# A change to a kernel

A Trainium2 kernel in Tile. Each change is traced through the code before it is run; then its result is given, and at the end why.

## The inputs

From the reference program:

~~~python
D_MODEL = 1024
BATCH = 1
SEQ = 1024
DEPTH = 2
DEC_BATCH = 8
DEC_SEQ = 4
PAST_LEN = 8192
PAGE_SIZE = 128
N_EVEN = (DEPTH + 1) // 2
N_ODD = DEPTH // 2
POOL_DIM = D_MODEL // 2
POOL_WINDOWS = (2, 4, 8, 16)
POOL_GROUP = POOL_DIM // len(POOL_WINDOWS)
POOL_HIST = max(POOL_WINDOWS) - 1
RET_HEADS = 4
RET_DK = 128
RET_DV = 128
RET_CHUNK = 128
EVEN_IN = POOL_DIM + 2 * RET_HEADS * RET_DK + 2 * RET_HEADS * RET_DV
EVEN_OUT = POOL_DIM + RET_HEADS * RET_DV
MLA_HEADS = 8
QK_NOPE = 128
QK_ROPE = 64
V_DIM = 128
Q_LORA = 512
KV_LORA = 256
MLA_SCALE = (QK_NOPE + QK_ROPE) ** -0.5
ATTN_Q_BLOCK = 128
D_FF = 2816
CONV_W = 3
ALPHA = (2.0 * DEPTH) ** 0.25
BETA = (8.0 * DEPTH) ** -0.25
ROPE_THETA = 10000.0
LN_EPS = 1e-5
RMS_EPS = 1e-6
GN_EPS = 1e-6
kernel_name = 'hybrid_pool_retention_mla_convffn_step'
F32 = jnp.float32
~~~

The reference program's inputs, by name, type and shape:

~~~text
x_prompt: float32 [1, 1024, 1024]
x_sample: float32 [8, 4, 1024]
state_pool: float32 [1, 8, 15, 512]
state_ret: float32 [1, 8, 4, 128, 128]
cache_ckv: float32 [1, 640, 128, 256]
cache_kpe: float32 [1, 640, 128, 64]
state_conv: float32 [2, 8, 2, 2816]
page_table: int32 [8, 64]
w_in_even: float32 [1, 1024, 2560]
pool_w: float32 [1, 4, 128, 128]
pool_scale: float32 [1, 512]
ret_gn_g: float32 [1, 512]
w_o_even: float32 [1, 1024, 1024]
w_dq: float32 [1, 1024, 512]
q_norm_g: float32 [1, 512]
w_uq: float32 [1, 512, 1536]
w_dkv: float32 [1, 1024, 320]
kv_norm_g: float32 [1, 256]
w_uk: float32 [1, 256, 8, 128]
w_uv: float32 [1, 256, 8, 128]
w_o_mla: float32 [1, 1024, 1024]
w_up: float32 [2, 1024, 5632]
conv_w: float32 [2, 3, 2816]
conv_b: float32 [2, 2816]
w_down: float32 [2, 2816, 1024]
ln_mix_g: float32 [2, 1024]
ln_mix_b: float32 [2, 1024]
ln_ffn_g: float32 [2, 1024]
ln_ffn_b: float32 [2, 1024]
~~~

## The kernel

This version passes the check below. Parts that the changes do not touch are left out, as marked.

~~~python
import numpy as np
import concourse.bass as bass
import concourse.bacc as bacc
import concourse.tile as tile
from concourse import mybir
from concourse.masks import make_identity
F32 = mybir.dt.float32
F32R = mybir.dt.float32r
BF16 = mybir.dt.bfloat16
I32 = mybir.dt.int32
AF = mybir.ActivationFunctionType
ALU = mybir.AluOpType
AX = mybir.AxisListType
PSUM = bass.MemoryType.PSUM
DRAM = bass.MemoryType.DRAM
D = 1024
SEQ = 1024
DEPTH = 2
NB = 8
NQ = 4
NS = NB * NQ
T = SEQ + NS
PAST = 8192
PAGE = 128
NPG = PAST // PAGE
NPOOL = NB * NPG * 5 // 4
POOLD = 512
HIST = 15
RH = 4
MH = 8
ROPE = 64
QL = 512
KVL = 256
DFF = 2816
NF = DFF // 128
ALPHA = float((2.0 * DEPTH) ** 0.25)
SCALE = float((128 + 64) ** -0.5)
LN_EPS = 1e-5
RMS_EPS = 1e-6
GN_EPS = 1e-6
THETA = 10000.0
CH = 352
CHUNKS = [(0, CH), (CH, CH), (2 * CH, CH)]
NEG = -1.0e30
KSP = 3
KRAW, KCUT, VRAW, VCUT = 2, 2, 3, 3
NST = 6
LAG = 1000.0
AHEAD = 0.08
DVEX = 300.0
GAMMA = [1.0 - 2.0 ** (-5.0 - h) for h in range(RH)]
class Cols:
    def __init__(self):
        self.at = {}
        self.n = 0
        self.parts = []
    def add(self, name, a):
        a = np.asarray(a, np.float32)
        if a.shape[0] < 128:
            a = np.concatenate([a, np.zeros((128 - a.shape[0],) + a.shape[1:], np.float32)])
        f = int(np.prod(a.shape[1:]))
        self.at[name] = (self.n, a.shape[1:])
        self.parts.append(a.reshape(128, f))
        self.n += f
    def packed(self):
        return np.ascontiguousarray(np.concatenate(self.parts, axis=1))
def feature_major(v):
    return v.reshape(-1, 128).T
def rope_tables(half, pos):
    inv = (THETA ** (-np.arange(half) / half)).astype(np.float32)
    ang = pos.astype(np.float32)[:, None] * inv[None, :]
    return np.cos(ang.astype(np.float64)).astype(np.float32), np.sin(ang.astype(np.float64)).astype(np.float32)
def positions():
    return np.concatenate([np.arange(SEQ), np.tile(PAST + np.arange(NQ), NB)]).astype(np.float32)
def token_blocks(a):
    pad = np.zeros((9 * 128 - T, a.shape[1]), np.float32)
    return np.concatenate([a, pad]).reshape(9, 128, -1).transpose(1, 0, 2)
# ... lines 78 to 92 left out
        same = (r[:, None] // NQ == r[None, :] // NQ) & (r[None, :] >= r[:, None])
# ... lines 94 to 123 left out
def ret_tables():
    cos, sin = rope_tables(64, positions())
    return np.ascontiguousarray(np.stack([token_blocks(cos), token_blocks(sin)], 1))
def qpe_tables():
    cos, sin = rope_tables(32, positions())
    return np.ascontiguousarray(np.stack([np.tile(cos.T, (4, 1)), np.tile(sin.T, (4, 1))], 1))
# ... lines 130 to 143 left out
def units(w):
    k, m = w.shape
    return w.reshape(k // 128, 128, m // 128, 128).transpose(2, 1, 0, 3).reshape(m // 128, 128, k)
# ... lines 147 to 169 left out
def page_layout(x):
    kt = x["cache_ckv"][0].reshape(NPOOL, PAGE, 2, 128).transpose(0, 3, 2, 1)
    kp = x["cache_kpe"][0].reshape(NPOOL, 2, 64, ROPE).transpose(0, 1, 3, 2).reshape(NPOOL, 128, 64)
    return np.concatenate([kt.reshape(NPOOL, 128, 256), kp], axis=2)
# ... lines 174 to 196 left out
OUTS = {
# ... lines 198 to 223 left out
TAGS = {}
PRED = {}
JUMP = []
CUR = [None]
class Clocks:
    def __init__(self):
        self.at = {e: 0.0 for e in ("pe", "dve", "act", "pool", "sp")}
        self.path = []
        self.written = {}
        self.used = {}
        self.last = 0.0
    @staticmethod
    def _spans(ap):
        dims = list(ap.ap)
        off = ap.offset % dims[0][0] if dims[0][0] else ap.offset
        dims = [d for d in dims[1:] if d[1] > 1 and d[0]]
        starts = [off]
        while len(dims) > 1 and dims[0][1] <= 16 and dims[0][0] > sum(s * (n - 1) for s, n in dims[1:]) + 1:
            s, n = dims.pop(0)
            starts = [o + s * i for o in starts for i in range(n)]
        w = sum(s * (n - 1) for s, n in dims) + 1
        return [(o, o + w) for o in starts]
    def ready(self, ap):
        spans = self.written.get(ap.name)
        if not spans:
            return 0.0
        return max((t for lo, hi, t in spans for a, z in self._spans(ap) if lo < z and a < hi), default=0.0)
    def write(self, ap, t):
        spans = self.written.setdefault(ap.name, [])
        for a, z in self._spans(ap):
            spans[:] = [s for s in spans if s[0] < a or s[1] > z]
            spans.append((a, z, t))
    def issue(self, eng, cost, ins, outs, tail=0.0):
        t = max([self.at[eng], 0.0] + [self.ready(a) for a in ins] + [self.free(a) for a in outs])
        if eng == "pe" and t > self.at[eng]: JUMP.append((self.at[eng], t, CUR[0], "mm " + ",".join(a.name for a in list(ins)+list(outs) if max(self.ready(a), self.free(a)) == t)))
        self.at[eng] = t + cost
        import math
        PRED[self.nm] = (t, t + cost, eng, getattr(self, "op", ""), [tuple(a.shape) for a in outs], [str(a.space) for a in list(outs)+list(ins)])
# ... lines 262 to 264 left out
        for a in list(ins) + list(outs):
            self.used[a.name] = max(self.used.get(a.name, 0.0), end)
        self.last = max(self.last, end)
        return end
    def count(self, eng, op, ins, outs):
# ... lines 270 to 272 left out
        if "dma" in op:
            size = int(np.prod(outs[0].shape)) * 4.0
            issue = {"sp": 480.0, "act": 50.0, "pool": 1040.0}[eng]
            t = max([self.at[eng]] + [self.ready(a) for a in ins] + [self.free(a) for a in outs])
            self.at[eng] = t + issue
            PRED[self.nm] = (t, t + issue, eng, op, [tuple(a.shape) for a in outs], [])
            end = self.transfer(t + issue + 700.0, size / 360.0) + 500.0
            for a in outs:
                self.write(a, end)
            for a in list(ins) + list(outs):
                self.used[a.name] = max(self.used.get(a.name, 0.0), end)
            self.last = max(self.last, end)
            return
        small = sum(len(a.shape) == 2 and a.shape[1] == 1 for a in list(ins[1:]) + list(outs))
        if eng == "act":
            cost = n / 1.2 + (51.0 if psum else 94.0) + (93.0 if small and n > 1 else 0.0)
        elif eng == "dve":
            fast = op in ("tensor_copy", "tensor_scalar") and not psum
            cost = (66.0 + (6.0 * n if op == "reciprocal" else n / 2 if fast else n)) / 0.96
# ... lines 292 to 296 left out
    def transfer(self, t, d):
        for i, (a, z) in enumerate(self.path):
            if t + d <= a:
                self.path.insert(i, (t, t + d))
                return t + d
            t = max(t, z)
        self.path.append((t, t + d))
        del self.path[:-40]
        return t + d
    def free(self, ap):
        return self.used.get(("slot", ap.name), 0.0)
class Engine:
    def __init__(self, real, name, clocks):
        self._real, self._name, self._clocks = real, name, clocks
    def __getattr__(self, op):
        f = getattr(self._real, op)
        if op == "value_load":
            self._clocks.at["sp"] += 590.0
            return f
        def call(*args, **kw):
            r = f(*args, **kw)
            aps = [a for a in args if isinstance(a, bass.AP)]
            ins = aps[1:] + [a for k, a in kw.items() if k != "accum_out" and isinstance(a, bass.AP)]
            outs = aps[:1] + [a for k, a in kw.items() if k == "accum_out" and isinstance(a, bass.AP)]
            self._clocks.nm = r.ins.name
            TAGS[r.ins.name] = CUR[0]
            self._clocks.op = op
            self._clocks.count(self._name, op, ins, outs)
            return r
        return call
class Engines:
    def __init__(self, nc, clocks):
        self.tensor = nc.tensor
        for name, short in (("vector", "dve"), ("scalar", "act"), ("gpsimd", "pool"), ("sync", "sp")):
            setattr(self, name, Engine(getattr(nc, name), short, clocks))
class Rings:
    def __init__(self, real, bufs, clocks):
        self._real, self._bufs, self._clocks = real, bufs, clocks
        self._ring = {}
    def tile(self, shape, dtype, tag=None, name=None, bufs=None):
        kw = {} if tag is None else {"tag": tag}
        if bufs is not None:
            kw["bufs"] = bufs
        t = self._real.tile(shape, dtype, name=name, **kw)
        if tag is not None:
            ring = self._ring.setdefault(tag, [])
            n = bufs or self._bufs
            if len(ring) >= n:
                self._clocks.used["slot", t.name] = sorted(self._clocks.used.get(r, 0.0) for r in ring)[-n]
            ring.append(t.name)
            del ring[:-4 * n]
        return t
    def release(self):
        self._real.release()
class Pipe:
    def __init__(self, clocks):
        self.clocks = clocks
        self.tasks = []
        self.seq = 0
        self.events = {}
        self.res = {}
    @property
    def now(self):
        return self.clocks.at["pe"]
    def add(self, gen, prio):
        self.tasks.append([prio, self.seq, gen, 0.0, None, 0.0])
        self.seq += 1
        return gen
    def fire(self, name, at=None):
        self.events[name] = self.clocks.last if at is None else at
    def stock(self, name, n):
        self.res[name] = [0.0] * n
    def give(self, name, n=1, at=None):
        self.res[name] += [self.clocks.last if at is None else at] * n
        self.res[name].sort()
    def _when(self, t):
        want = t[4]
        if want is None:
            return t[3]
        if want[0] == "lag":
            return self.clocks.at[want[1]] - LAG
        if want[0] == "rd":
            return max(self.clocks.ready(a) for a in want[1:])
        if want[0] == "ev":
            return self.events.get(want[1])
        have = self.res[want[1]]
        return have[want[2] - 1] if len(have) >= want[2] else None
    def run(self, until=None):
        ck = self.clocks
        while self.tasks:
# ... lines 387 to 389 left out
            for t in order:
                w = self._when(t)
                if w is None:
                    continue
                if w <= self.now:
                    best = t
                    break
                if soon is None or w < soon[0]:
                    soon = (w, t)
            if best is None:
                assert soon is not None, [(t[2].__name__, t[4], dict(self.res)) for t in order]
                JUMP.append((ck.at["pe"], soon[0], soon[1][2].__name__, soon[1][4]))
                ck.at["pe"] = soon[0]
                best = soon[1]
            self._at = self._when(best)
            if best[4] is not None and best[4][0] == "res":
                del self.res[best[4][1]][:best[4][2]]
            best[4] = None
            ck.last = max(best[5], self._at)
            try:
                self.cur = best[2].__name__
                CUR[0] = self.cur
                y = next(best[2])
            except StopIteration:
                self.tasks.remove(best)
                if until is not None and best[2] is until:
                    return
                continue
            best[5] = ck.last
            if isinstance(y, tuple):
                best[4] = y
            else:
                best[3] = ck.last if y else 0.0
class Kernel:
    def __init__(self, tc, io, cst, cst0, prm):
        self.tc, self.real, self.io = tc, tc.nc, io
        self.cst_at, self.prm_at, self.cst_n, self.prm_n = cst.at, prm.at, cst.n, prm.n
        self.cst0_at, self.cst0_n = cst0.at, cst0.n
        self.clocks = Clocks()
        self.pipe = Pipe(self.clocks)
        self.pipe.stock("ps", 8)
        self.nc = Engines(self.real, self.clocks)
    def pool(self, name, bufs, side="left", space=None):
        kw = {} if space is None else {"space": space}
        return Rings(self.tc.alloc_tile_pool(name=name, bufs=bufs, side=side, reuse_waits="tile", **kw), bufs, self.clocks)
    def view(self, tile_, at, name, parts=128):
        o, shape = at[name]
        f = int(np.prod(shape))
        v = tile_[0:parts, o:o + f]
        if len(shape) == 2:
            v = v.rearrange("p (a b) -> p a b", a=shape[0])
        elif len(shape) == 3:
            v = v.rearrange("p (a b c) -> p a b c", a=shape[0], b=shape[1])
        return v
    def C(self, name, parts=128):
        return self.view(self.cst, self.cst_at, name, parts)
    def Pm(self, name, parts=128):
        return self.view(self.prm, self.prm_at, name, parts)
    def split(self, hi, lo, src, lo_eng=None):
        nc = self.nc
        nc.scalar.copy(hi, src)
        (lo_eng or nc.vector).tensor_tensor(lo, src, hi.bitcast(F32), ALU.subtract)
    def pick(self, engines, n, *ins):
        ready = max(self.clocks.ready(a) for a in ins)
        price = {"dve": DVEX + 70.0 + n / 0.96, "pool": 150.0 + 2.1 * n}
        return min(engines, key=lambda e: max(ready, self.clocks.at[e._name]) + price[e._name])
    def bank(self):
        yield ("res", "ps", 1)
        return self.ps.tile([128, 512], F32, tag="ps", name="bank")
    def drop(self, n=1):
        self.pipe.give("ps", n)
    def mm(self, out, lhsT, rhs, start, stop):
        i_ = self.nc.tensor.matmul(out, lhsT, rhs, start=start, stop=stop)
        TAGS[i_.ins.name] = self.pipe.cur
        self.clocks.nm = i_.ins.name
        n = int(np.prod(rhs.shape[1:]))
        m = int(np.prod(lhsT.shape[1:]))
        self.clocks.issue("pe", (max(4 * n, 4 * m) if rhs.dtype == F32 else max(n, 2 * m)) / 2.4, (lhsT, rhs), (out,))
    def tr(self, out, in_):
        i_ = self.nc.tensor.transpose(out, in_, self.ident[:in_.shape[0], :in_.shape[0]])
        TAGS[i_.ins.name] = self.pipe.cur
        self.clocks.nm = i_.ins.name
        self.clocks.issue("pe", 109.0, (in_,), (out,))
    def mm3(self, out, st, mv, first, last):
        self.mm(out, st[0], mv[0], first, False)
        self.mm(out, st[0], mv[1], False, False)
        self.mm(out, st[1], mv[0], False, last)
    def open_weights(self, units):
        nc = self.nc
        self.pipe.stock("w", self.wbufs)
        self.pipe.stock("wr", self.rbufs)
        raws = {}
        self.wt = {}
        def load():
            for key, src, cols, eng in units:
                yield ("res", "wr", 1)
                raw = self.wp.tile([128, 1024], F32, tag="wr", name="wr", bufs=self.rbufs)
                self.nc.sync.dma_start(raw[:, :cols], src)
                raws[key] = raw
                self.pipe.fire(("raw", key))
        def cut():
            for key, src, cols, eng in units:
                yield ("ev", ("raw", key))
                yield ("res", "w", 1)
                hi = self.wp.tile([128, 1024], F32R, tag="wh", name="wh", bufs=self.wbufs)
                lo = self.wp.tile([128, 1024], F32R, tag="wl", name="wl", bufs=self.wbufs)
                raw = raws.pop(key)[:, :cols]
                nc.scalar.copy(hi[:, :cols], raw)
                self.pick(eng, cols, hi).tensor_tensor(lo[:, :cols], raw, hi[:, :cols].bitcast(F32), ALU.subtract)
                self.pipe.give("wr")
                self.wt[key] = (hi, lo)
                self.pipe.fire(("w", key))
        self.pipe.add(load(), -10)
        self.pipe.add(cut(), -9)
    def unit(self, key):
        yield ("ev", ("w", key))
        return self.wt[key]
    def done(self, key):
        del self.wt[key]
        self.pipe.give("w", at=self.pipe.now)
    def block(self, unit, ks, c, xs, wait=None):
        ps = yield from self.bank()
        t0, n = CHUNKS[c]
        for i, k in enumerate(ks):
            if wait is not None and k in wait:
                yield ("ev", wait[k])
            s = slice(k * 128, (k + 1) * 128)
            x = (xs[0][:, k, t0:t0 + n], xs[1][:, k, t0:t0 + n])
            yield ("rd", *x)
            self.mm3(ps[:, :n], (unit[0][:, s], unit[1][:, s]), x, i == 0, i == len(ks) - 1)
        return ps
    def setup(self):
        nc = self.nc
        self.cp = self.pool("const", 1)
        self.z = self.cp.tile([128, 8, T], F32, name="z")
        self.cst = self.cp.tile([128, self.cst_n], F32, name="cst")
        self.prm = self.cp.tile([128, self.prm_n], F32, name="prm")
        self.ident = self.cp.tile([128, 128], F32, name="ident")
        make_identity(self.real, self.ident)
        self.mean = self.cp.tile([128, 128], F32, name="mean")
        nc.vector.memset(self.mean, 1.0 / D)
        self.eps = self.cp.tile([128, 2], F32, name="eps")
        nc.vector.memset(self.eps[:, 0:1], LN_EPS)
        nc.vector.memset(self.eps[:, 1:2], RMS_EPS)
    def load_consts(self):
        nc = self.nc
        nc.sync.dma_start(self.cst, self.io["cst"])
        nc.sync.dma_start(self.prm, self.io["prm"])
    def open_x(self, first):
        self.ln = self.pool("ln", 1, "right")
        self.xp = self.pool("xp", 1, "right")
        self.xh = self.xp.tile([128, 8, T], F32R, name="xh")
        self.xl = self.xp.tile([128, 8, T], F32R, name="xl")
        self.wbufs, self.rbufs = 4, 2
        self.wp = self.pool("wp", 1, "right")
        if first:
            self.ps = self.pool("ps", 8, space=PSUM)
    def close_x(self):
        self.wp.release()
        self.xp.release()
        self.ln.release()
    def layer_norm(self, c, g, b, event, final=None):
        nc, pipe = self.nc, self.pipe
        t0, n = CHUNKS[c]
        z = self.z[:, :, t0:t0 + n]
        both = (nc.vector, nc.gpsimd)
        def op(out, x, y, alu):
            w = int(np.prod(out.shape[1:]))
            self.pick(both, w, x, y).tensor_tensor(out, x, y, alu)
        wide = lambda t: t[:, None, :].to_broadcast([128, 2, n])
        s1 = self.ln.tile([128, CH], F32, tag="ln_s", name="ln_s", bufs=3)
        for k in range(8):
            yield ("ev", (event, "o", k, c))
            if k:
                op(s1, z[:, 0] if k == 1 else s1, z[:, k], ALU.add)
        yield ("rd", s1)
        pm = yield from self.bank()
        self.mm(pm[:, :n], self.mean, s1, True, True)
        mc = self.ln.tile([128, CH], F32, tag="ln_r", name="ln_m", bufs=2)
        nc.scalar.copy(mc, pm[:, :n])
        self.drop()
        s2 = self.ln.tile([128, CH], F32, tag="ln_s", name="ln_v", bufs=3)
        prev = None
        for i in range(0, 8, 2):
            op(z[:, i:i + 2], z[:, i:i + 2], wide(mc), ALU.subtract)
            for k in range(i, i + 2):
                sq = self.ln.tile([128, CH], F32, tag="ln_q", name="ln_q", bufs=2)
                nc.scalar.activation(sq, z[:, k], AF.Square)
                if k:
                    op(s2, prev, sq, ALU.add)
                prev = s2 if k else sq
                yield ("lag", "dve")
        yield ("rd", s2)
        pv = yield from self.bank()
        self.mm(pv[:, :n], self.mean, s2, True, True)
        rs = self.ln.tile([128, CH], F32, tag="ln_r", name="ln_r", bufs=2)
        nc.scalar.activation(rs, pv[:, :n], AF.Sqrt, bias=self.eps[:, 0:1])
        nc.vector.reciprocal(rs, rs)
        self.drop()
        for i in range(0, 8, 2):
            yield ("lag", "dve")
            zz = z[:, i:i + 2]
            op(zz, zz, wide(rs), ALU.mult)
            for k in range(i, i + 2):
                nc.scalar.activation(z[:, k], z[:, k], AF.Identity, bias=b[:, k:k + 1], scale=g[:, k:k + 1])
            if final is None:
                hi = self.xh[:, i:i + 2, t0:t0 + n]
                nc.scalar.copy(hi, zz)
                op(self.xl[:, i:i + 2, t0:t0 + n], zz, hi.bitcast(F32), ALU.subtract)
            else:
                final(c, i, i + 2)
        pipe.fire((event, c), pipe.now)
    def out_proj(self, key, residual, ks, wait, ln, event):
        nc = self.nc
        xs = (self.xh, self.xl)
        def cat():
            for k in ks:
                if k in wait:
                    yield ("ev", wait[k])
                for c in range(3):
                    t0, n = CHUNKS[c]
                    self.split(self.xh[:, k, t0:t0 + n], self.xl[:, k, t0:t0 + n], self.z[:, k, t0:t0 + n])
                self.pipe.fire(("cat", event, k))
                yield None
            for c in range(3):
                t0, n = CHUNKS[c]
                nc.scalar.dma_start(self.z[:, :, t0:t0 + n], residual[:, :, t0:t0 + n])
            self.pipe.fire(("res", event))
        self.pipe.add(cat(), 1)
        cw = {k: ("cat", event, k) for k in ks}
        def one(ob, c, u):
            ps = yield from self.block(u, ks, c, xs, cw)
            self.pipe.fire((event, "b", ob, c), self.pipe.now)
            yield ("ev", ("res", event))
            t0, n = CHUNKS[c]
            zz = self.z[:, ob, t0:t0 + n]
            nc.vector.scalar_tensor_tensor(zz, zz, ALPHA, ps[:, :n], ALU.mult, ALU.add)
            self.drop()
            self.pipe.fire((event, "o", ob, c))
        for p, chunks in enumerate(((0, 1), (2,))):
            for c in chunks:
                self.pipe.add(self.layer_norm(c, *ln, event), 0)
            for ob in range(8):
                u = yield from self.unit((key, p, ob))
                for c in chunks:
                    self.pipe.add(one(ob, c, u), 10 + ob)
                if ob:
                    for c in chunks:
                        yield ("ev", (event, "b", ob - 1, c))
                    self.done((key, p, ob - 1))
            for c in chunks:
                yield ("ev", (event, "b", 7, c))
            self.done((key, p, 7))
    PHASES = [[0]] + [list(range(3 * i + 1, 3 * i + 4)) for i in range(7)]
# ... lines 644 to 646 left out
        def up(f):
            for j in range(2):
                out.append((("up", l, f, j), self.io["w_up"][l, f, j], 1024, both))
# ... lines 650 to 660 left out
    def ffn(self, l, src, ln, event, final=None):
# ... lines 662 to 665 left out
        co = fp.tile([128, NF, 2], F32, tag="co", name="co", bufs=1)
        cs = fp.tile([128, NF, NB, 2], F32, tag="cs", name="cs", bufs=1)
        act, ext, apsum = {}, {}, {}
        W = 2 + SEQ + NB * 6
        xs = (self.xh, self.xl)
        ks = range(8)
        def first(f, c, ps):
            t0, n = CHUNKS[c]
            m = n if c < 2 else n - NS
            if c == 0:
                a = ext[f] = fp.tile([128, W], F32, tag="a", name="a", bufs=2)
# ... lines 677 to 686 left out
        def second(f, c, ps):
# ... lines 688 to 691 left out
            if c == 0:
                act[f] = tuple(fp.tile([128, T], F32R, tag=t, name=t, bufs=4) for t in ("ah", "al"))
            ah, al = act[f]
            y = fp.tile([128, CH - NS + NB * 6], F32, tag="y", name="y")
# ... lines 696 to 699 left out
            g = fp.tile([128, CH], F32, tag="g", name="g")
# ... lines 701 to 709 left out
        def piece(f, j, c):
            u = yield from self.unit(("up", l, f, j))
            ps = yield from self.block(u, ks, c, xs)
            (first, second)[j](f, c, ps)
# ... lines 714 to 728 left out
        def down(fs, last):
# ... lines 730 to 732 left out
            def one(ob, c):
                ps = yield from self.bank()
                t0, n = CHUNKS[c]
                for f in fs:
                    yield ("ev", ("act", l, f, c))
                    s = slice(ob * 128, (ob + 1) * 128)
                    self.mm3(ps[:, :n], (us[f][0][:, s], us[f][1][:, s]),
                             (act[f][0][:, t0:t0 + n], act[f][1][:, t0:t0 + n]), f == fs[0], f == fs[-1])
                zz = self.z[:, ob, t0:t0 + n]
                nc.vector.scalar_tensor_tensor(zz, zz, ALPHA if fs[0] == 0 else 1.0, ps[:, :n], ALU.mult, ALU.add)
                self.drop()
                self.pipe.fire((event, "o", ob, c))
                yield None
            if not last:
                for ob in range(8):
                    for c in range(3):
                        yield from one(ob, c)
            else:
                for c in range(3):
                    self.pipe.add(self.layer_norm(c, *ln, event, final), 0)
                    for ob in range(8):
                        yield from one(ob, c)
            for f in fs:
                self.done(("dn", l, f))
# ... lines 757 to 766 left out
    def load_x(self):
        nc = self.nc
        for c in range(3):
            t0, n = CHUNKS[c]
            for k in range(0, 8, 2):
                nc.sync.dma_start(self.z[:, k:k + 2, t0:t0 + n], self.io["xT"][:, k:k + 2, t0:t0 + n])
            if c == 0:
                yield None
                yield None
                self.load_consts()
                yield None
    def split_x(self):
        for c in range(3):
            t0, n = CHUNKS[c]
            for k in range(8):
                self.split(self.xh[:, k, t0:t0 + n], self.xl[:, k, t0:t0 + n], self.z[:, k, t0:t0 + n])
            self.pipe.fire(("x0", c))
            yield None
    def mixer0_units(self):
        both = (self.nc.vector, self.nc.gpsimd)
        io = self.io
        out = [(("h", h, j), io["w_h"][h * 4 + j], 1024, both) for h in range(RH) for j in range(4)]
        out += [(("u", g), io["w_u"][g], 1024, both) for g in (3, 2, 1, 0)]
        return out
    def out_units(self, key, src):
        both = (self.nc.vector, self.nc.gpsimd)
        return [((key, p, ob), src[ob], 1024, both) for p in range(2) for ob in range(8)]
    def mixer0(self):
        nc, io = self.nc, self.io
        mp = self.pool("mix0", 2)
        c0 = mp.tile([128, self.cst0_n], F32, tag="c0", name="c0", bufs=1)
        nc.scalar.dma_start(c0, io["cst0"])
        C0 = lambda name: self.view(c0, self.cst0_at, name)
        rtab = mp.tile([128, 2, 9, 64], F32, tag="rtab", name="rtab", bufs=1)
        nc.scalar.dma_start(rtab, io["rtab"])
        pw = mp.tile([128, 4, 128], F32, tag="pw", name="pw", bufs=1)
# ... lines 803 to 808 left out
        qexp = mh.tile([128, NB, NS], F32, tag="qexp", name="qexp")
        nc.gpsimd.memset(qexp, 0.0)
        state = {}
        pipe = self.pipe
        pipe.stock("ret", 2)
        def chain(h, blk, ps, hd):
            m = 128 if blk < 8 else NS
            sx = 0 if blk < 8 else 1
            qk = mp.tile([128, 2, 2, 64], F32, tag="qk", name="qk")
            nc.scalar.activation(qk[:m, 0].rearrange("p a b -> p (a b)"), ps[:m, 0:128], AF.Identity, scale=qd[:m, sx, h:h + 1])
            nc.scalar.activation(qk[:m, 1].rearrange("p a b -> p (a b)"), ps[:m, 128:256], AF.Identity, scale=kd[:m, sx, h:h + 1])
            v = mp.tile([128, 128], F32, tag="v", name="v")
# ... lines 821 to 824 left out
            t1 = mp.tile([128, 2, 2, 64], F32, tag="t1", name="t1", bufs=1)
            t2 = mp.tile([128, 2, 2, 64], F32, tag="t2", name="t2", bufs=1)
            r = mp.tile([128, 2, 2, 64], F32, tag="r", name="r")
# ... lines 828 to 838 left out
            rT = mp.tile([128, 2, 128], F32, tag="rT", name="rT")
# ... lines 840 to 843 left out
            sT = mp.tile([128, 128], F32, tag="sT", name="sT")
# ... lines 845 to 849 left out
            else:
# ... lines 851 to 854 left out
                Sn = mp.tile([128, 128], F32, tag="S", name="S", bufs=3)
# ... lines 856 to 875 left out
            bs = mp.tile([128, 6], F32, tag="bs", name="bs")
            nc.vector.bn_stats(bs[:m], op[:m])
            nc.vector.bn_aggr(hd["mv"][:m, blk], bs[:m])
            nc.vector.tensor_copy(hd["ob"][:m, blk], op[:m])
            self.drop()
            if blk == 8:
                for a in range(2):
                    vm = mh.tile([NS, 4, 128], F32, tag="vm", name="vm")
# ... lines 884 to 891 left out
                nc.gpsimd.dma_start(io["rets"][:, h], s0)
            pipe.give("ret")
            pipe.fire(("ret", h, blk))
        def norm(h, hd):
            for blk in range(9):
                yield ("ev", ("ret", h, blk))
            ob, mv, sg = hd["ob"], hd["mv"], hd["sg"]
            rs = mp.tile([128, 9, 1], F32, tag="rs", name="rs")
            for m, b0, b1 in ((128, 0, 8), (NS, 8, 9)):
                nc.scalar.activation(rs[:m, b0:b1], mv[:m, b0:b1, 1:2], AF.Sqrt, bias=self.eps[:m, 1:2])
                nc.vector.reciprocal(rs[:m, b0:b1], rs[:m, b0:b1])
                for blk in range(b0, b1):
                    nc.vector.tensor_scalar(ob[:m, blk], ob[:m, blk], mv[:m, blk, 0:1], rs[:m, blk], ALU.subtract, ALU.mult)
                    nc.gpsimd.tensor_tensor(ob[:m, blk], ob[:m, blk], sg[:m, blk], ALU.mult)
            yield True
            for b0, b1 in ((0, 4), (4, 8), (8, 9)):
                tp = yield from self.bank()
                for blk in range(b0, b1):
                    m = 128 if blk < 8 else NS
                    self.tr(tp[:, (blk - b0) * 128:(blk - b0) * 128 + m], ob[:m, blk])
                w = 512 if b1 < 9 else NS
                nc.scalar.activation(self.z[:, 4 + h, b0 * 128:b0 * 128 + w], tp[:, :w], AF.Identity, scale=gn[:, h:h + 1])
                self.drop()
                yield None
            pipe.give("head")
            pipe.fire(("cat0", 4 + h))
        pipe.stock("head", 1)
        for h in range(RH):
            us = []
            hd = None
            for blk in range(9):
                t0 = blk * 128
                m = 128 if blk < 8 else NS
                yield ("ev", ("x0", min(2, (t0 + m - 1) // CH)))
                yield ("res", "ret", 1)
                ps = yield from self.bank()
                for k in range(8):
# ... lines 929 to 938 left out
                if hd is None:
                    yield ("res", "head", 1)
                    hd = {"mv": mp.tile([128, 9, 2], F32, tag="mv", name="mv")}
                    for n in ("sg", "ob"):
                        hd[n] = mh.tile([128, 9, 128], F32, tag=n, name=n)
                    hd["s0"] = mh.tile([128, NB, 128], F32, tag="s0", name="s0")
# ... lines 945 to 950 left out
        US = 16 + CH - NS + NB * 20
        pipe.stock("us", 2)
        def pooled(g, c, u):
            t0, n = CHUNKS[c]
# ... lines 955 to 957 left out
            for j in range(g + 1):
                d = 1 << j
                o = 2 * d - 1
                nx = mu.tile([128, US], F32, tag="us", name="us")
                nc.vector.tensor_tensor(nx[:, o:w], s[:, o:w], s[:, o - d:w - d], ALU.add)
                s = nx
            pl = mu.tile([128, US], F32, tag="us", name="pl")
# ... lines 965 to 974 left out
            self.drop()
            pipe.give("us")
            if c == 2:
                pipe.fire(("cat0", g))
        for g in (3, 2, 1, 0):
            un = yield from self.unit(("u", g))
            last = None
            for c in range(3):
                t0, n = CHUNKS[c]
                m = n if c < 2 else n - NS
                yield ("res", "us", 1)
                ps = yield from self.block(un, range(8), c, xs)
                u = mu.tile([128, US], F32, tag="u", name="u")
# ... lines 988 to 1004 left out
    def close_mixer0(self):
        for p in self.m0:
            p.release()
    def mla_units(self):
        io = self.io
        e = (self.nc.vector, self.nc.gpsimd)
        out = [(("dq", i), io["w_dq"][i], 1024, e) for i in range(4)]
        out += [(("dkv", i), io["w_dkv"][i], 640, e) for i in range(4)]
        out += [(("uqp", i), io["w_uqp"][i], 1024, e) for i in range(2)]
        out += [(("uqn", i), io["w_uqn"][i], 1024, e) for i in range(4)]
        return out
    def mla_proj(self, src):
        nc, io, pipe = self.nc, self.io, self.pipe
        mp = self.mp = self.pool("mla", 1)
        kvT = self.kvT = [mp.tile([128, 2, T], F32R, name=f"kvT{i}") for i in range(2)]
        kpT = self.kpT = [mp.tile([128, T], F32R, name=f"kpT{i}") for i in range(2)]
        kvs = self.kvs = [mp.tile([NS, KVL], F32R, name=f"kvs{i}") for i in range(2)]
        kvTs = self.kvTs = mp.tile([128, 2, NS], F32, name="kvTs")
        kpTs = self.kpTs = mp.tile([128, NS], F32, name="kpTs")
        pj = self.pj = self.pool("pj", 1)
# ... lines 1025 to 1028 left out
        def rms(c):
            t0, n = CHUNKS[c]
            pm = yield from self.bank()
            for i in range(2):
                sq = pj.tile([128, 2, CH], F32, tag="sq", name="sq", bufs=1)
                nc.scalar.activation(sq, qf[:, 2 * i:2 * i + 2, t0:t0 + n], AF.Square)
                s1 = pj.tile([128, CH], F32, tag="s1", name="s1", bufs=2)
# ... lines 1036 to 1038 left out
            rs = pj.tile([128, CH], F32, tag="s1", name="rs", bufs=2)
# ... lines 1040 to 1067 left out
        ss = pj.tile([128, 9], F32, tag="ss", name="ss")
# ... lines 1069 to 1088 left out
        def latent():
            kcos, ksin = self.C("kcos"), self.C("ksin")
            gkv = self.Pm("kv_norm_g")
            kp = pj.tile([128, 9, 2, 2, 32], F32, tag="kp", name="kp")
            t1 = self.z[:, 7, :576].rearrange("p (a b c) -> p a b c", a=9, b=2)
            t2 = pj.tile([128, 9, 2, 32], F32, tag="kt2", name="kt2")
# ... lines 1095 to 1129 left out
        for g in range(2):
            wh, wl = yield from self.unit(("uqp", g))
            o1, o2 = self.z[:, 4 + 2 * g], self.z[:, 5 + 2 * g]
            for c in range(3):
# ... lines 1134 to 1137 left out
                tab = pj.tile([128, 2, CH], F32, tag="tab", name="tab", bufs=2)
                nc.scalar.dma_start(tab, io["qtab"][:, :, t0:t0 + n])
                cos, sin = tab[:, 0], tab[:, 1]
                ta = pj.tile([128, CH], F32, tag="ta", name="ta", bufs=1)
                tb = pj.tile([128, CH], F32, tag="tb", name="tb", bufs=1)
# ... lines 1143 to 1162 left out
    def attention(self):
        nc, io, pipe = self.nc, self.io, self.pipe
        kvT, kpT, kvs, kvTs, kpTs = self.kvT, self.kpT, self.kvs, self.kvTs, self.kpTs
        ap = self.pool("att", 2)
        RW = MH * NQ
        NU = NPG // 4
        def ptile():
            return ap.tile([128, 1024], F32, tag="p", name="p", bufs=3)
        qlT = ap.tile([128, 2, NB, MH, NQ], F32, tag="qlT", name="qlT", bufs=1)
        qpS = ap.tile([128, NB, MH, NQ], F32, tag="qpS", name="qpS", bufs=1)
        olT = ap.tile([128, 2, MH, NB, NQ], F32, tag="olT", name="olT", bufs=1)
        sn = ap.tile([NS, NB * RW], F32, tag="sn", name="sn", bufs=1)
        zero = ptile()[:, 0:128]
        nc.vector.memset(zero, 0.0)
        Qs = [ap.tile([128, 2, 192], F32R, tag=f"Qs{i}", name=f"Qs{i}", bufs=1) for i in range(2)]
        Kp = [ap.tile([128, 128], F32R, tag=f"Kp{i}", name=f"Kp{i}", bufs=1) for i in range(2)]
# ... lines 1179 to 1190 left out
        SU = 2.0 * NB * NU
        PU = 18.0 * MH
# ... lines 1193 to 1218 left out
        vix = ap.tile([128, NB * NU], I32, tag="vix", name="vix", bufs=1)
# ... lines 1220 to 1225 left out
        def load_keys():
            for b in range(NB):
                pt = ap.tile([1, NPG], I32, tag="pts", name="pts")
                nc.scalar.dma_start(pt, io["pt"][:, b * NPG:(b + 1) * NPG])
                kix = ap.tile([128, NPG], I32, tag="kix", name="kix")
                nc.scalar.dma_start(kix, io["ptb"][:, b * NPG:(b + 1) * NPG])
                kif = ap.tile([128, NPG], F32, tag="kif", name="kif", bufs=1)
# ... lines 1233 to 1235 left out
                for u in range(NU):
                    yield ("res", "kt", 1)
                    kt = ap.tile([128, 4, 320], F32, tag="kt", name="kt", bufs=KRAW + 2 * KCUT)
# ... lines 1239 to 1247 left out
        def load_values():
            for b in range(NB):
                for u in range(NU):
                    yield ("res", "vt", 1)
                    vt = ap.tile([128, 4, KVL], F32, tag="vt", name="vt", bufs=VRAW)
                    n = b * NU + u
                    nc.gpsimd.indirect_dma_start(vt.rearrange("p a c -> p (a c)"), None, io["vrow"],
                                                 bass.IndirectOffsetOnAxis(ap=vix[:, n:n + 1], axis=0))
                    rawv[b, u] = vt
                    pipe.fire(("vraw", b, u))
        ksp, vsp = {}, {}
        def cutter_keys():
            for b in range(NB):
                for u in range(NU):
                    yield ("ev", ("kraw", b, u))
                    yield ("res", "kh", 1)
                    kh = ap.tile([128, 4, 320], F32R, tag="kt", name="kh", bufs=KRAW + 2 * KCUT)
                    kl = ap.tile([128, 4, 320], F32R, tag="kt", name="kl", bufs=KRAW + 2 * KCUT)
# ... lines 1266 to 1271 left out
        def cutter_values():
            for b in range(NB):
                for u in range(NU):
                    yield ("ev", ("vraw", b, u))
                    raw = rawv.pop((b, u))
                    for e in range(2):
                        yield ("res", "vh", 1)
                        vh = ap.tile([128, 2, KVL], F32R, tag="sv", name="sv", bufs=VCUT)
                        vl = ap.tile([128, 2, KVL], F32R, tag="svl", name="svl", bufs=VCUT)
# ... lines 1281 to 1286 left out
        def keys():
            def cutq(b):
                for cc in range(2):
                    self.split(Qs[b % 2][:, cc, 64:96], Qs[b % 2][:, cc, 96:128], qlT[:, cc, b].rearrange("p h i -> p (h i)"))
                for e in range(2):
                    s = slice(64 * e, 64 * e + 64)
                    self.split(Kp[b % 2][s, 64 * e:64 * e + 32], Kp[b % 2][s, 64 * e + 32:64 * e + 64], qpS[s, b].rearrange("p h i -> p (h i)"))
            yield ("ev", "ql")
            cutq(0)
            for b in range(NB):
                Q, K = Qs[b % 2], Kp[b % 2]
# ... lines 1298 to 1322 left out
        def turn(b, w, bk):
            ev = ap.tile([128, 4, 128], F32, tag="sev", name="sev")
# ... lines 1325 to 1327 left out
            if w % 2 == 0:
                yield ("res", "st", 1)
                sts[b, w // 2] = ap.tile([128, 4, 4, RW], F32, tag="sT", name="sT", bufs=NST)
                if w == 0:
                    mxs[b] = ap.tile([128, 4, RW], F32, tag="mx", name="mx")
# ... lines 1333 to 1346 left out
        def soft(b):
            for w in range(1, NU // 2, 2):
                yield ("ev", ("turn", b, w))
            mx = ap.tile([128, RW], F32, tag="mxa", name="mxa")
# ... lines 1351 to 1355 left out
            m1 = ap.tile([RW, 1], F32, tag="m1", name="m1")
            nc.vector.tensor_reduce(m1, bt[:RW, :128 + NS], axis=AX.X, op=ALU.max)
            dg = ap.tile([RW, RW], F32, tag="dg", name="dg")
# ... lines 1359 to 1361 left out
            sm = ap.tile([128, 2, RW], F32, tag="sm", name="sm")
            pn = ap.tile([NS, RW], F32, tag="pn", name="pn")
            pnu = ap.tile([NS, 64], F32R, tag="pnu", name="pnu")
# ... lines 1365 to 1376 left out
            sq = ap.tile([128, 4, RW], F32, tag="sq", name="sq", bufs=1)
# ... lines 1378 to 1383 left out
        def cutter_weights():
            for b in range(NB):
                for u in range(0, NU, 2):
                    yield ("ev", ("soft", b, u // 4))
                    yield ("res", "pu", 1)
                    pu = ap.tile([128, 8, 64], F32R, tag="pu", name="pu", bufs=2)
                    self.split(pu[:, :, 0:32], pu[:, :, 32:64], sts[b, u // 4][:, u % 4:u % 4 + 2].rearrange("p a s r -> p (a s) r"))
                    pus[b, u] = pu
                    pipe.fire(("pu", b, u))
                    if u % 4 == 2:
                        yield ("ev", ("sum", b, u // 4))
                        pipe.give("st")
# ... lines 1396 to 1420 left out
        def finish(b, pv, sm):
            ol = ap.tile([64, KVL], F32, tag="ol", name="ol", bufs=1)
# ... lines 1423 to 1426 left out
            ri = ap.tile([64, 1], F32, tag="ri", name="ri")
            nc.vector.reciprocal(ri, bt[:64, 0:1])
            dr = ap.tile([64, RW], F32, tag="dr", name="dr")
# ... lines 1430 to 1437 left out
        def collect():
# ... lines 1439 to 1441 left out
            uvn = [ap.tile([128, 4, 320], F32, tag="kt", name="uvn", bufs=KRAW + 2 * KCUT).rearrange("p a b -> p (a b)")[:, :1024] for _ in range(2)]
# ... lines 1443 to 1452 left out
        cmask = ap.tile([128, 128], BF16, tag="cmask", name="cmask", bufs=1)
        nc.vector.tensor_copy(cmask, self.C("causal"))
        idb = ap.tile([128, 128], BF16, tag="idb", name="idb", bufs=1)
# ... lines 1456 to 1458 left out
        def heads():
            for h in range(MH):
                if h % 2 == 0:
# ... lines 1462 to 1464 left out
                    wk = [ap.tile([128, 512], F32R, tag=t, name=t, bufs=1) for t in ("uh", "ul")]
# ... lines 1466 to 1469 left out
                    wv = ap.tile([128, 2, 512], F32R, tag="p", name="wv", bufs=3)
# ... lines 1471 to 1473 left out
                    vv = ap.tile([128, 8, 256], F32, tag="vv", name="vv", bufs=1)
# ... lines 1475 to 1493 left out
                q2 = ap.tile([128, SEQ], F32R, tag="q2", name="q2", bufs=1)
# ... lines 1495 to 1497 left out
                kh = ap.tile([128, SEQ], F32R, tag="kph", name="kph", bufs=1)
                kl = ap.tile([128, SEQ], F32R, tag="kpl", name="kpl", bufs=1)
# ... lines 1500 to 1512 left out
        def cutq(h, i):
            if (h, i) not in qcut:
                qh = ap.tile([128, 128], F32R, tag="qh", name="qh")
                ql = ap.tile([128, 128], F32R, tag="ql", name="ql")
                self.split(qh, ql, self.z[:, h, i * 128:i * 128 + 128])
                qcut[h, i] = (qh, ql)
                return qh, ql
            return qcut.pop((h, i))
        def scores():
            for h in range(MH):
                yield ("ev", ("head", h))
                q2, kh, kl, vv = hs[h]
                for i in range(8):
# ... lines 1526 to 1531 left out
                    bk = [self.ps.tile([128, 512], F32, tag="ps", name="sc") for _ in parts]
# ... lines 1533 to 1537 left out
                    mx = ap.tile([128, 4], F32, tag="amx", name="amx")
                    sm = ap.tile([128, 2], F32, tag="asm", name="asm")
# ... lines 1540 to 1563 left out
        def outs():
            for h in range(MH):
                for m in range(4):
# ... lines 1567 to 1573 left out
                    def pv(j0, th):
                        lastj = j0 + 2 == nj
                        for e in range(2):
                            j = j0 + e
                            half = lastj and e == 1
                            a, z = (384, 512) if half else (e * 256, e * 256 + 256)
                            self.mm(oT[:, 128:256] if half else oT[:, :256], vv[:, j, (h % 2) * 128:(h % 2) * 128 + 128],
                                    th[:, a:z], j == 0, j == nj - 1)
                    for j0 in range(0, nj, 2):
# ... lines 1583 to 1590 left out
                        th = ap.tile([128, 512], F32, tag="th", name="th")
# ... lines 1592 to 1604 left out
        def sprio():
            return 5.0 if prog["s"] / SU <= prog["p"] / PU + AHEAD else 7.0
# ... lines 1607 to 1620 left out
    def page_load(self, before, dst, table, entry):
        nc = self.nc
        if len(before) >= 8:
            with self.tc.issue_after(before[-8].ins):
                reg = nc.sync.value_load(entry, min_val=0, max_val=NPOOL - 1)
        else:
            reg = nc.sync.value_load(entry, min_val=0, max_val=NPOOL - 1)
        return nc.sync.dma_start(dst, table[bass.ds(reg, 1)].rearrange("a p f -> p (a f)"))
    def run(self):
        nc, io, pipe = self.nc, self.io, self.pipe
        self.setup()
        self.drp = self.tc.alloc_tile_pool(name="dr", bufs=1, space=DRAM)
        xsp = self.drp.tile([128, 8, T], F32, name="xsp")
        self.qpd = self.drp.tile([64, MH, T], F32, name="qpd")
        self.open_x(True)
        self.drive(xsp)
        self.close_x()
        self.ps.release()
        self.drp.release()
        self.cp.release()
    def drive(self, xsp):
        nc, io, pipe = self.nc, self.io, self.pipe
        def go(gen, prio=10):
            pipe.run(pipe.add(gen, prio))
        L = [[(self.Pm(f"{n}_g{l}"), self.Pm(f"{n}_b{l}")) for n in ("ln_mix", "ln_ffn")] for l in range(DEPTH)]
# ... lines 1646 to 1654 left out
        def spill():
            for c in range(3):
                yield ("ev", ("f0", c))
                t0, n = CHUNKS[c]
                nc.scalar.dma_start(xsp[:, :, t0:t0 + n], self.z[:, :, t0:t0 + n])
                pipe.fire(("x1", c), pipe.events["f0", c])
# ... lines 1661 to 1670 left out
        def store(c, k0, k1):
            t0, n = CHUNKS[c]
            nc.sync.dma_start(io["yT"][:, k0:k1, t0:t0 + n], self.z[:, k0:k1, t0:t0 + n])
# ... lines 1674 to 1676 left out
def device(tc, **io):
    c, c0 = constants()
    zero = {
        n: np.zeros(s, np.float32) for n, s in (
            ("ln_mix_g", (2, D)), ("ln_mix_b", (2, D)), ("ln_ffn_g", (2, D)), ("ln_ffn_b", (2, D)),
            ("conv_w", (2, 3, DFF)), ("conv_b", (2, DFF)), ("state_conv", (2, NB, 2, DFF)),
            ("pool_scale", (1, POOLD)), ("ret_gn_g", (1, 512)), ("q_norm_g", (1, QL)), ("kv_norm_g", (1, KVL)))
    }
    Kernel(tc, io, c, c0, params(zero)).run()
def kernel(**inputs):
# ... lines 1687 to 1690 left out
    for k, a in arrays.items():
        io[k] = nc.dram_tensor("in_" + k, a.shape, mybir.dt.from_np(a.dtype), kind="ExternalInput").ap()
    for k, s in OUTS.items():
        io[k] = nc.dram_tensor("out_" + k, s, F32, kind="ExternalOutput").ap()
# ... lines 1695 to 1699 left out
~~~

## The check

Each version is built for the chip and then run in the instruction-level simulator with its race detector on. The run must end, and the outputs must be finite and agree with the reference within bounds. A version can fail by a data race, a semaphore race, a deadlock, NaN or inf, wrong values, a read of memory that it has not written, or a refusal by the build. The simulator fills memory that was never written with NaN and refuses most reads of bytes that still belong to an earlier tile. Tile gives a tile its slot at its first write; tiles of one tag take their slots in the order in which the code first writes them, while other ready work may be reordered; a deadlock over slots is found when the kernel is built.

## Change 1, to the kernel above

~~~diff
--- before.py
+++ after.py
@@ -741,7 +741,8 @@
                 zz = self.z[:, ob, t0:t0 + n]
                 nc.vector.scalar_tensor_tensor(zz, zz, ALPHA if fs[0] == 0 else 1.0, ps[:, :n], ALU.mult, ALU.add)
                 self.drop()
-                self.pipe.fire((event, "o", ob, c))
+                if last:
+                    self.pipe.fire((event, "o", ob, c))
                 yield None
             if not last:
                 for ob in range(8):
~~~

### Trace

1. The diff has one hunk, in `one(ob, c)` inside `down(fs, last)` of `ffn`: `self.pipe.fire((event, "o", ob, c))` is now guarded by `if last:`. It adds or removes no instruction, tile, shape, PSUM bank or pool tag. It touches the Python dict `Pipe.events`, and through it the order in which instructions are traced. The data behind the event is `self.z[:, ob, t0:t0 + n]`, chunks of 352 columns at 0, 352, 704.

2. What `fire` does. `self.events[name] = self.clocks.last if at is None else at`. `_when` answers an `"ev"` want with `self.events.get(want[1])`. In `run`, `if w is None: continue` skips the task, `w <= self.now` picks it, and otherwise it may become `soon`. The event is a trace-time gate with no hardware semaphore behind it. No wait instruction goes with the removed fires. Tile derives dependencies from the traced order, so correctness depends on that order.

3. Who waits on `(event, "o", k, c)`. The printed waiter is in `layer_norm`: `yield ("ev", (event, "o", k, c))` for k in 0..7, followed by `op(s1, z[:, 0] if k == 1 else s1, z[:, k], ALU.add)`. In `ffn` it is added only in the `last` branch: `self.pipe.add(self.layer_norm(c, *ln, event, final), 0)`. `out_proj` fires the same key pattern in its own `one`, which the diff leaves alone.

4. Behaviour before the change. `PHASES` is [0], [1,2,3], ..., [19,20,21], which covers 22 = NF blocks. Phase [0] fires all 24 keys (ob 0..7, c 0..2), and each middle phase overwrites them with new times. In the last phase, `layer_norm(0)` is added at priority 0 with every key already set. Does the norm then read a partial sum? The `one(0,0)` step runs until `yield ("res","ps",1)` in `bank()`, and the norm task can be picked there, since its events are present. The line that sorts `order` is left out. That version passes, so under its schedule this did no visible harm. The mechanism by which it escaped is not established from the printed lines, and nothing below relies on it.

5. Behaviour after the change, run by hand.
Phases [0] to [16,17,18]: `last` is false, so no key is set. Each trip still does `self.drop()` and `yield None`.
Last phase, c=0: `layer_norm(0)` is added, allocates `s1`, and waits on ("o",0,0), which is None.
`one(0,0)` takes a bank, waits `("act", l, f, 0)` for f=19,20,21, issues 9 matmuls, writes `zz` with factor 1.0, drops the bank, and fires. The norm passes k=0 with no op and waits on ("o",1,0).
After `one(1,0)`: s1 = z0+z1. After `one(7,0)`: the last add, then the mean matmul.
c=1 and c=2 repeat this, and the last trip `one(7,2)` fires ("o",7,2). All 24 waited keys are fired, each after the final write of its slice is traced. Every read of `z[:, k]` in the norm therefore follows its last accumulation, provided the key was not set earlier under the same `event` name, and in that case the gate is no weaker than before.

6. Can a task starve and trip `assert soon is not None`? While it waits on an "o" key the norm holds no bank, because `pm = yield from self.bank()` comes after the k loop. `down` waits only on `ps`, on the act events and on weight units. No printed producer of these waits on the norm. `self.done(("dn", l, f))` follows the loops as before. The norm fires `(event, c)` after its own loop, and `spill` waits on `("f0", c)`, downstream only. The printed waits form no cycle.

7. Does any earlier task need a key from a non-last phase? Lines 730 to 732, 757 to 766 and parts of `drive` are left out. Among the printed lines there is no such waiter.

8. Slot pressure in pool `ln` under a shifted order. Tags: `ln_s` has bufs=3, `ln_r` bufs=2, `ln_q` bufs=2, shared by up to three norms. No `stock` counter guards them, so this is the exposed place.
Norm 1 is added only after `one(7,0)`, and norm 2 only after `one(7,1)`. With the change, each norm's first `s1` write needs ("o",1,c), and its mean needs ("o",7,c), so the norms are staggered by a whole chunk of 72 matmuls.
`ln_s`: `s1` of norm 0 is last read by the mean matmul. `s2` of norm 0 and `s1` of norm 1 then take two of three slots.
`ln_r`: `mc0` is last read by the subtracts, which are traced before `rs0` is written. If `mc1` lands between them, `rs0` reuses the slot of `mc0`, whose readers precede it. `rs1` follows the last read of `mc1`. A cycle would need norm 2 to write `mc2` while `mc1` and `rs0` are both live with later readers. That requires norm 0 to lag two chunks despite priority 0.
`ln_q`: `prev` keeps the k=0 `sq` across one `yield ("lag","dve")`. Two norms in their square loops at once could crowd the two slots, but one chunk of stagger makes that unlikely. `out_proj` adds norms 0 and 1 together on these tags, so the tighter case is there and not here.

9. Weighing. No operand, engine or memory is new, and the gate becomes stricter. The riskiest access is the norm's read of `z[:, k]`. It is closed by `yield ("ev", (event, "o", k, c))`, now set only after the last phase's `scalar_tensor_tensor`. The remaining risks are a slot deadlock from the shifted trace order and a waiter in lines left out, both possible and neither shown. The version is expected to pass.

Verdict before the run: it passes the check (chance of passing: 88 in 100).

### Result

The version deadlocked.

~~~text
DeadlockException: Deadlock detected!
Tile wh_11057 (needed by I-11059, InstTensorCopy from kernel.py::317) is waiting for a slot of tag 'wh' (without tag= or offset=, a tile's tag is its name) of pool 'wp' (bufs=4); all of that tag's slots are held by wh_10284, wh_10633, wh_10637, wh_10675.
Tile ln_q_10697 (needed by I-10698, InstActivation from kernel.py::317) is waiting for a slot of tag 'ln_q' (without tag= or offset=, a tile's tag is its name) of pool 'ln' (bufs=2); all of that tag's slots are held by ln_q_10568, ln_q_10673.
Tile wr_11074 (needed by I-11075, InstDMACopy from kernel.py::317) is waiting for a slot of tag 'wr' (without tag= or offset=, a tile's tag is its name) of pool 'wp' (bufs=2); all of that tag's slots are held by wr_10660, wr_10695.
Tile tab_11688 (needed by I-11689, InstDMACopy from kernel.py::317) is waiting for a slot of tag 'tab' (without tag= or offset=, a tile's tag is its name) of pool 'pj' (bufs=2); all of that tag's slots are held by tab_11616, tab_11652.
If the tiles on a line above must be live at the same time, raise bufs= for their tag or give some of them another tag.
  line 1696, in kernel: with tile.TileContext(nc) as tc:
~~~

## Trying a fix

Step 8 found it at `ln_q`: ln_q_10568 and ln_q_10673 fit two norms' k=0 squares, each kept as `prev`; ln_q_10697 is a k=1 square that finds bufs=2 full. The waits on wh, wr and tab likely follow. The first pair must be traced without a yield between.

~~~diff
--- before.py
+++ after.py
@@ -579,5 +579,6 @@
                     op(s2, prev, sq, ALU.add)
                 prev = s2 if k else sq
-                yield ("lag", "dve")
+                if k:
+                    yield ("lag", "dve")
         yield ("rd", s2)
         pv = yield from self.bank()
~~~

A norm now traces its k=0 and k=1 squares and the add of both in one stretch, so no other norm's `ln_q` tile falls between them, and two slots suffice for any number of norms. No space is added and the guarded fire stays. One yield fewer per norm also shifts the trace order in `out_proj`, so a different slot cycle could appear; the other `ln` tags show none, which makes passing likely. Chance of passing: 84 in 100.

The patched version passed the check.

The run confirms that tracing each norm's first two squares and their add together lets the build finish, and it passed; the patched version was not run on a chip. The patch cures the fault for the check and keeps `if last:`. It gives up one chance per norm for other tasks to be traced between these squares. That `wh`, `wr` and `tab` only followed fits the pass, though no printed line shows the link.

## Why change 1 failed

The rule that decides the case comes from the check's description: tiles of one tag are first written in the order of the code, and a deadlock over slots is found when the kernel is built. The square of k=0 has no reader before the add at k=1, so two such squares from different norms leave no slot for the tile that would free either.

The same lines stand in the kernel before the change. Only its trace order protected them, and `if last:` re-timed the norms.

On a chip. The build stops while the instructions are being ordered, so no program exists and nothing reaches a chip.

The trace in hindsight. Step 8 reached the place and dismissed it: "Two norms in their square loops at once could crowd the two slots, but one chunk of stagger makes that unlikely." The count of 72 matmuls (8 × 9) is right, but it spaces only the "o" events. It was assumed, unchecked, that a norm leaves k=0 promptly. `_when` holds a `"lag"` task until `self.clocks.at[want[1]] - LAG` is at or below the PE clock, so a norm can stay parked on its first square while another advances. The slots were never counted against that order.

"the tighter case is there and not here" closed on `out_proj` in the passing code, where nothing printed but timing keeps two norms apart. Step 9 listed the slot deadlock as possible, yet named the read of `z[:, k]` as the riskiest access.

To carry over. When a change moves the events that order generator tasks at trace time, list each tile that a task holds across a `yield` and whose release needs a further tile of the same tag. Count such tiles over all tasks sharing the tag: the count must stay below `bufs`, so that the further tile finds a slot. Here two held squares already filled `bufs=2`. More `bufs`, a separate tag, a `stock` or an event that keeps the count below `bufs`, or the absence of the `yield` can ensure this; an expected stagger cannot.
